# A change to a kernel

A Trainium2 kernel in raw Bass. Each change is traced through the code before it is run; then its result is given, and at the end why.

## The inputs

From the reference program:

~~~python
D_MODEL = 1024
BATCH = 1
SEQ = 1024
DEPTH = 2
N_META = 16
N_A_LAYERS = DEPTH // 2
N_B_LAYERS = DEPTH - N_A_LAYERS
POOL_WINDOWS = (2, 4, 8, 16)
N_POOL_GROUPS = len(POOL_WINDOWS)
POOL_GROUP_DIM = D_MODEL // N_POOL_GROUPS
HEAD_DIM = 64
N_Q_HEADS = D_MODEL // HEAD_DIM
N_KV_HEADS = max(1, N_Q_HEADS // 8)
GROUP = N_Q_HEADS // N_KV_HEADS
ATTN_DIM = N_Q_HEADS * HEAD_DIM
KV_DIM = N_KV_HEADS * HEAD_DIM
WINDOW = 128
BLOCK = 128
N_BUCKETS = 32
MAX_DISTANCE = 128
D_FF = (((8 * D_MODEL + 2) // 3 + 255) // 256) * 256
EPS = 1e-6
PAD_FRONT = (-N_META) % BLOCK
DEPTH_2 = 1
D_MIX = D_MODEL
D_A = D_MIX // 2
D_B = D_MIX - D_A
HEAD_A = 64
G_A = D_A // HEAD_A
HEAD_B = 64
H_B = D_B // HEAD_B
CHUNK = 128
DECAY_RANK = 64
ICLR_RANK = 64
LN_EPS = 1e-5
GN_EPS = 64e-5
ALPHA = (2 * DEPTH_2) ** 0.25
BETA = (8 * DEPTH_2) ** -0.25
N_COLS_A = 3 * D_A
N_COLS_B = 4 * D_B + DECAY_RANK + ICLR_RANK
N_COLS = N_COLS_A + N_COLS_B
_drawn_inputs = setup_inputs
def setup_inputs(seed=0):
    out = dict(first_inputs(seed))
    for name, value in second_inputs(seed + 1).items():
        if name != "x":
            out[name + "_2"] = value
    return out
def setup_inputs(seed=0):
    import zlib
    import numpy as np
    out = dict(_drawn_inputs(seed))
    spreads = {}
    factors = {'b_k': 24.984,
     'b_q': 3.522,
     'sinks': 8.0,
     'ln_v_g_2': 6.254,
     'ln_v_b_2': 28.554,
     'w_up_2': 4.854,
     'k_k_2': 25.876,
     'gn_g_2': 8.0,
     'gn_b_2': 42.921,
     'ln_b_2': 2.858,
     'b_spatial_2': 3.606}
    for name, (base, spread) in spreads.items():
        noise = np.random.default_rng([zlib.crc32(name.encode()), seed]).standard_normal(out[name].shape)
        drawn = base * np.exp(spread * noise) if base else spread * noise
        out[name] = __import__('jax').numpy.asarray(drawn.astype(out[name].dtype))
    for name, factor in factors.items():
        out[name] = (out[name] * factor).astype(out[name].dtype)
    return out
~~~

## The kernel

This version passes the check below. Parts that the changes do not touch are left out, as marked.

~~~python
import concourse.bass as bass
from concourse import mybir
from contextlib import ExitStack, contextmanager
from itertools import count, groupby
f32 = mybir.dt.float32
f32r = mybir.dt.float32r
ALU = mybir.AluOpType
ACT = mybir.ActivationFunctionType
P = 128
D = 1024
KC = D // P
SEQ = 1024
# ... lines 13 to 182 left out
def pool_stage(b, fetch, residual, store, post_gain, pre_gain, bias):
    nc, ins = b.nc, b.ins
    G = len(POOLS)
    N = len(TILES_META)
    BANDS = C_MBAND - C_BAND
    XS = 6
    with b.stage() as ctx:
# ... lines 190 to 193 left out
        xn = b.sb(ctx, "xn", [P, 2, D])
        gpost = b.sb(ctx, "gpost", [P, D])
        gpre = b.sb(ctx, "gpre", [P, D])
        scale = b.sb(ctx, "pool_scale_rows", [P, D])
# ... lines 198 to 206 left out
        tp = b.ps(ctx, "pool_tp", [P, KC, P])
# ... lines 208 to 229 left out
        with nc.Block() as block:
            @block.sync
            def _(sp):
# ... lines 233 to 237 left out
                def keep(t):
                    sp.wait_ge(s["x"], t + 1)
                    sp.dma_start(store[cols(t), :], b.Y[0:rows(t), t]).then_inc(s["stored"], 16)
# ... lines 241 to 245 left out
                sp.dma_start(scale[:, :], rows_of(ins["pool_scale"][0])).then_inc(s["weights"], 16)
                load(2)
                sp.dma_start(gpost[:, :], rows_of(post_gain)).then_inc(s["gains"], 16)
                load(3)
                sp.dma_start(gpre[:, :], rows_of(pre_gain)).then_inc(s["gains"], 16)
                sp.dma_start(b.ident[:, :], ins["cst"][:, C_ID:C_ID + P]).then_inc(s["gains"], 16)
# ... lines 252 to 260 left out
                sp.wait_ge(s["stored"], 16 * N)
# ... lines 262 to 275 left out
            def _(act):
                act.wait_ge(s["eps"], 1)
                def square(t, src, row, total, root):
# ... lines 279 to 281 left out
                    act.activation(st[0:r, row + 1, t:t + 1], st[0:r, row, t:t + 1], ACT.Sqrt, bias=b.eps[0:r], scale=1.0 / D).then_inc(s[root], 1)
# ... lines 283 to 287 left out
                for k in range(N + 5):
# ... lines 289 to 306 left out
                    if 0 <= t < N:
                        act.wait_ge(s["tp"], t + 1)
                        act.activation(placed(b.XH, t), gathered(turned(t), t), ACT.Copy).then_inc(s["xh"], 1)
# ... lines 310 to 312 left out
            def _(dve):
# ... lines 314 to 316 left out
                def low(t):
                    if 0 <= t < N:
                        dve.wait_ge(s["xh"], t + 1)
                        dve.tensor_tensor(placed(b.XL, t), gathered(turned(t), t), placed(b.XH, t).bitcast(f32), ALU.subtract).then_inc(s["xl"], 1)
                inverted(0)
                inverted(1)
                for k in range(N + 5):
# ... lines 324 to 326 left out
                    if 0 <= t < N:
                        r = rows(t)
                        dve.wait_ge(s["ss1"], t + 1)
                        dve.wait_ge(s["gains"], 48)
                        dve.tensor_tensor(b.Y[0:r, t], mx[0:r, t % 2], gpost[0:r], ALU.mult).then_inc(s["xg"], 1)
                        dve.wait_ge(s["sd1"], t + 1)
                        dve.reciprocal(st[0:r, 5, t:t + 1], st[0:r, 4, t:t + 1]).then_inc(s["r1"], 1)
                        dve.wait_ge(s["r1"], t + 1)
                        dve.wait_ge(s["xg"], t + 1)
                        dve.scalar_tensor_tensor(b.Y[0:r, t], b.Y[0:r, t], st[0:r, 5, t:t + 1], xin[0:r, t % XS], ALU.mult, ALU.add).then_inc(s["x"], 1)
                    t = k - 3
                    if 0 <= t < N:
                        r = rows(t)
                        dve.wait_ge(s["sd2"], t + 1)
                        dve.reciprocal(st[0:r, 8, t:t + 1], st[0:r, 7, t:t + 1]).then_inc(s["r2"], 1)
                        dve.wait_ge(s["r2"], t + 1)
                        if t >= 2:
                            dve.wait_ge(s["tp"], t - 1)
                        dve.scalar_tensor_tensor(xn[0:r, t % 2], b.Y[0:r, t], st[0:r, 8, t:t + 1], gpre[0:r], ALU.mult, ALU.mult).then_inc(s["xn"], 1)
# ... lines 346 to 350 left out
                    if k == 0:
                        dve.wait_ge(s["weights"], 48)
                        for c in range(2 * G):
                            dve.scalar_tensor_tensor(wraw[:, c], wraw[:, c], gmix[:, c:c + 1], scale[:, 256 * (c // 2):256 * (c // 2 + 1)], ALU.mult, ALU.mult).then_inc(s["wg"], 1)
# ... lines 355 to 362 left out
            def _(pe):
# ... lines 364 to 369 left out
                for k in range(N + 4):
# ... lines 371 to 391 left out
                    if 0 <= t < N:
                        r = rows(t)
                        if t == 0:
                            pe.wait_ge(s["gains"], 48)
                            bias.emptied(pe)
                        pe.wait_ge(s["xn"], t + 1)
                        if t == N - 3:
                            pe.wait_ge(s["pl"], N)
                        elif t > N - 3:
                            pe.wait_ge(s["xg"], t + 1)
                        elif t:
                            pe.wait_ge(s["xl"], t)
                        for f in range(KC):
                            last = pe.transpose(turned(t)[:, f, 0:r], xn[0:r, t % 2, f * P:(f + 1) * P], b.ident[0:r, 0:r])
                        last.then_inc(s["tp"], 1)
                    t = k - 1
                    if 0 <= t < N:
                        r = rows(t)
                        pe.wait_ge(s["pl"], t + 1)
                        if t >= 2:
                            pe.wait_ge(s["xg"], t - 1)
# ... lines 413 to 422 left out
class Tail:
    STEPS = 5
    def __init__(self, b, ctx, name, tiles, residual, store, post_gain, pre_gain=None, modulate=None, cols=None,
                 ready=None, junk=None, tp=None, sole=False, loads=2, slots=2, lag_2=2, lag_h=3, lag_l=None):
        self.b, self.tiles, self.residual, self.store = b, tiles, residual, store
        self.post_gain, self.pre_gain, self.modulate = post_gain, pre_gain, modulate
        self.loads, self.slots, self.N = loads, slots, len(tiles)
        self.lag_2, self.lag_h, self.lag_l = lag_2, lag_h, lag_l or slots + 2
        self.cols = cols or (lambda t: slice(tiles[t][0], tiles[t][0] + tiles[t][1]))
        self.ready = ready or (lambda eng, t: None)
        self.sole = sole
        self.rx = b.sb(ctx, name + "rx", [P, loads, D])
        self.junk = junk if junk is not None else b.sb(ctx, name + "junk", [P, D])
        self.xn = b.sb(ctx, name + "xn", [P, 2, D])
        self.gpost = b.sb(ctx, name + "gpost", [P, D])
        self.gpre = b.sb(ctx, name + "gpre", [P, D]) if pre_gain is not None else None
        self.scale = b.sb(ctx, name + "scale", [P, KC]) if modulate else None
        self.shift = b.sb(ctx, name + "shift", [P, KC]) if modulate else None
# ... lines 441 to 447 stand in the diff
        sp.dma_start(self.gpost[:, :], rows_of(self.post_gain)).then_inc(s, 16)
        self.gains = 16
        if self.gpre is not None:
            sp.dma_start(self.gpre[:, :], rows_of(self.pre_gain)).then_inc(s, 16)
            self.gains += 16
        if self.modulate:
            sp.dma_start(self.scale[:, :], self.modulate[0].rearrange("(k p) -> p k", p=P), allow_slow_non_contiguous=True).then_inc(s, 16)
            sp.dma_start(self.shift[:, :], self.modulate[1].rearrange("(k p) -> p k", p=P), allow_slow_non_contiguous=True).then_inc(s, 16)
            self.gains += 32
    def load(self, sp, t):
        r = self.tiles[t][1]
        if t >= self.loads:
            sp.wait_ge(self.s["x"], t - self.loads + 1)
        sp.dma_start(self.rx[0:r, t % self.loads], self.residual(t)).then_inc(self.s[f"rx{t % self.loads}"], 16)
    def keep(self, sp, t):
        c, r = self.tiles[t]
        sp.wait_ge(self.s["x"], t + 1)
        sp.dma_start(self.store[c:c + r, :], self.b.Y[0:r, t]).then_inc(self.s["stored"], 16)
    def sync(self, sp):
        ahead = self.loads - 1
# ... lines 468 to 473 left out
        sp.wait_ge(self.s["stored"], 16 * self.N)
    def gpsimd(self, pool):
        for t in range(0 if self.sole else self.N):
            s, r, Y = self.s, self.tiles[t][1], self.b.Y
            pool.wait_ge(s[f"rx{t % self.loads}"], 16 * (t // self.loads + 1))
            pool.wait_ge(s["xg"], t + 1)
            pool.tensor_tensor(Y[0:r, t], Y[0:r, t], self.rx[0:r, t % self.loads], ALU.add).then_inc(s["x"], 1)
    def _square(self, act, t, row, total, root):
# ... lines 482 to 484 left out
        act.activation(st[0:r, row + 1, t:t + 1], st[0:r, row, t:t + 1], ACT.Sqrt, bias=self.b.eps[0:r], scale=1.0 / D).then_inc(self.s[root], 1)
# ... lines 486 to 490 left out
    def scalar_first(self, act, t):
        if 0 <= t < self.N:
            self.ready(act, t)
            self._square(act, t, 0, "ss1", "sd1")
    def scalar_kept(self, act, t, i):
        s, st, half = self.s, self.st, slice(512, D)
        self.ready(act, t)
        act.activation(self.junk[:, half], self.b.Y[:, t, half], ACT.Square, accum_out=st[:, 6, t:t + 1]).then_inc(s["kept"], 1)
        act.wait_ge(s["kept"], i + 1)
        act.activation(st[:, 7, t:t + 1], st[:, 6, t:t + 1], ACT.Identity, bias=self.b.eps[:, :], scale=1.0 / D).then_inc(s["root"], 1)
    def scalar_late(self, act, t, bank, i):
        s, st = self.s, self.st
        act.activation(self.junk[:, 0:512], bank, ACT.Square, accum_out=st[:, 0, t:t + 1]).then_inc(s["ss1"], 1)
        act.wait_ge(s["ss1"], t + 1)
        act.wait_ge(s["root"], i + 1)
        act.activation(st[:, 1, t:t + 1], st[:, 0, t:t + 1], ACT.Sqrt, bias=st[:, 7, t:t + 1], scale=1.0 / D).then_inc(s["sd1"], 1)
    def vector_late(self, dve, t, bank, first):
        s, st, Y = self.s, self.st, self.b.Y
        dve.wait_ge(s["sd1"], t + 1)
        dve.reciprocal(st[:, 2, t:t + 1], st[:, 1, t:t + 1]).then_inc(s["r1"], 1)
        dve.wait_ge(s["r1"], t + 1)
        first(dve.scalar_tensor_tensor(Y[:, t, 0:512], bank, st[:, 2, t:t + 1], self.gpost[:, 0:512], ALU.mult, ALU.mult))
        dve.scalar_tensor_tensor(Y[:, t, 512:D], Y[:, t, 512:D], st[:, 2, t:t + 1], self.gpost[:, 512:D], ALU.mult, ALU.mult).then_inc(s["xg"], 1)
        dve.wait_ge(s[f"rx{t % self.loads}"], 16 * (t // self.loads + 1))
        dve.wait_ge(s["xg"], t + 1)
        dve.tensor_tensor(Y[:, t], Y[:, t], self.rx[:, t % self.loads], ALU.add).then_inc(s["x"], 1)
    def scalar_second(self, act, t):
        if 0 <= t < self.N and not self.modulate:
            act.wait_ge(self.s["x"], t + 1)
            self._square(act, t, 3, "ss2", "sd2")
    def scalar_scaled(self, act, t):
        s = self.s
        if 0 <= t < self.N and not self.modulate and self.gpre is None and not self.diagonal:
            r = self.tiles[t][1]
            act.wait_ge(s["r2"], t + 1)
            if t >= 2:
                act.wait_ge(s["tp"], t - 1)
            act.activation(self.xn[0:r, t % 2], self.b.Y[0:r, t], ACT.Copy, scale=self.st[0:r, 5, t:t + 1]).then_inc(s["xn"], 1)
    def scalar_high(self, act, t):
        s = self.s
        if 0 <= t < self.N:
            r = self.tiles[t][1]
            if self.modulate and t == 0:
                act.wait_ge(s["gains"], self.gains)
            if self.modulate and t >= 2:
                act.wait_ge(s["xl"], t - 1)
            for i, f in enumerate(self._halves(t)):
# ... lines 538 to 546 stand in the diff
            return self.xn[:, t % 2].rearrange("p (k t) -> p k t", t=P)[:, f]
        return self.tp[:, t % self.slots, f, 0:self.tiles[t][1]]
    def vector(self, dve, k):
        if self.sole:
            self.vector_low(dve, k - self.lag_l)
        self.vector_first(dve, k)
        if self.lag_2 == 1:
            self.vector_second(dve, k - 1)
        if not self.sole:
            self.vector_low(dve, k - self.lag_l)
        if self.lag_2 > 1:
            self.vector_second(dve, k - self.lag_2)
    def vector_first(self, dve, t):
        s, st, Y = self.s, self.st, self.b.Y
        if t == 0:
            dve.wait_ge(s["gains"], self.gains)
        if 0 <= t < self.N:
            r = self.tiles[t][1]
            self.ready(dve, t)
            dve.wait_ge(s["sd1"], t + 1)
            dve.reciprocal(st[0:r, 2, t:t + 1], st[0:r, 1, t:t + 1]).then_inc(s["r1"], 1)
            dve.wait_ge(s["r1"], t + 1)
            dve.scalar_tensor_tensor(Y[0:r, t], Y[0:r, t], st[0:r, 2, t:t + 1], self.gpost[0:r], ALU.mult, ALU.mult).then_inc(s["xg"], 1)
            if self.sole:
                dve.wait_ge(s[f"rx{t % self.loads}"], 16 * (t // self.loads + 1))
                dve.wait_ge(s["xg"], t + 1)
                dve.tensor_tensor(Y[0:r, t], Y[0:r, t], self.rx[0:r, t % self.loads], ALU.add).then_inc(s["x"], 1)
    def _halves(self, t):
        return [slice(0, KC)] if t + 1 < self.N else [slice(0, KC // 2), slice(KC // 2, KC)]
    def vector_low(self, dve, t):
        if 0 <= t < self.N:
            r, o = self.tiles[t][1], self.cols(t)
            for i, f in enumerate(self._halves(t)):
                dve.wait_ge(self.s["xh"], t + i + 1)
                dve.tensor_tensor(self.b.XL[:, f, o], self._turned(t, f), self.b.XH[:, f, o].bitcast(f32), ALU.subtract).then_inc(self.s["xl"], 1)
    def vector_second(self, dve, t):
        s, st, Y, xn = self.s, self.st, self.b.Y, self.xn
# ... lines 584 to 586 left out
        if not self.modulate:
            dve.wait_ge(s["sd2"], t + 1)
            dve.reciprocal(st[0:r, 5, t:t + 1], st[0:r, 4, t:t + 1]).then_inc(s["r2"], 1)
            if self.diagonal:
                dve.wait_ge(s["r2"], t + 1)
                if t >= 2:
                    dve.wait_ge(s["tp"], t - 1)
                dve.tensor_scalar(xn[0:r, t % 2, 0:r], self.b.ident[0:r, 0:r], st[0:r, 5, t:t + 1], None, ALU.mult).then_inc(s["xn"], 1)
            if self.gpre is not None:
                dve.wait_ge(s["r2"], t + 1)
# ... lines 597 to 602 stand in the diff
        s, r = self.s, self.tiles[t][1]
        src = self.b.Y[0:r, t] if self.modulate or self.diagonal else self.xn[0:r, t % 2]
# ... lines 605 to 611 stand in the diff
            for f in range(half.start, half.stop):
                if self.diagonal:
                    last = pe.matmul(self.tp[:, t % self.slots, f, 0:r], src[:, f * P:(f + 1) * P], self.xn[0:r, t % 2, 0:r], start=True, stop=True)
                else:
                    last = pe.transpose(self.tp[:, t % self.slots, f, 0:r], src[:, f * P:(f + 1) * P], self.b.ident[0:r, 0:r])
            last.then_inc(s["tp"], 1)
HALF_Q = NQ // 2
QUARTER = 4 * P
def strassen_ffn(b, fetch, name, layer, off, NS, make_tail, first_gain):
    nc, ins = b.nc, b.ins
    half = 512 + off // 2
    W = half // NS
    N = NQ - 2
# ... lines 625 to 632 left out
    FIRST_TILE = 1 if off else 0
    with b.stage() as ctx:
        ps = b.ps(ctx, name + "ps", [P, 8, 512])
        with ExitStack() as early:
# ... lines 637 to 645 left out
            md_odd = b.sb(early, name + "md", [P, D]) if off else None
            mt = b.sb(early, name + "mt", [P, 2, META]) if off else None
# ... lines 648 to 651 left out
        strips = b.sb(ctx, name + "strips", [P, 512]) if off else None
        Y = b.Y[:, :, :].rearrange("p t d -> p (t d)")
# ... lines 654 to 659 left out
        md = (Y[:, 15 * QUARTER:15 * QUARTER + D], md_odd[:, :]) if off else None
# ... lines 661 to 677 left out
        tp = ps[:, bank_b[0]:bank_b[0] + 4].rearrange("p (s c) (f t) -> p s (c f) t", s=2, t=P)
# ... lines 679 to 684 left out
        tail = make_tail(ctx, out_ready, tp)
# ... lines 686 to 715 left out
        AHEAD = 3
# ... lines 717 to 719 left out
        def loads(n):
# ... lines 721 to 782 left out
        LATE = range(FIRST_TILE + 4, FIRST_TILE + 8)
        kept_at = {P4_FIRST + 5 + i: i for i in range(4)}
        SPLIT_AT = P3_FIRST + 5
        with nc.Block() as block:
            @block.sync
            def _(sp):
# ... lines 789 to 927 left out
                sp.wait_ge(tail.s["stored"], 16 * tail.N)
# ... lines 929 to 946 left out
            def _(act):
# ... lines 948 to 1056 left out
                def keep_and_load(t):
                    tail.keep(act, t)
                    if t + tail.loads < tail.N:
                        tail.load(act, t + tail.loads)
# ... lines 1061 to 1065 left out
                done = {P1_FIRST + AHEAD: (P1_FIRST - 1, bank_b, 0, 0), P6_FIRST + AHEAD: (P6_FIRST - 1, bank_b, 1, 1), P3_FIRST + AHEAD: (P3_FIRST - 1, bank_a, 0, 1)}
                for n in range(BEFORE, len(steps)):
                    if n in done:
                        copies(*done[n])
                    if off and n == 7:
# ... lines 1071 to 1073 left out
                    if off and n == P1_FIRST + 2:
# ... lines 1075 to 1089 left out
                    if n in kept_at:
                        tail.scalar_kept(act, LATE[kept_at[n]], kept_at[n])
                    if n == SPLIT_AT + 1:
                        if first_gain:
                            act.wait_ge(s["first"], 1)
                        else:
                            act.wait_ge(b.s_first, 16 * b.fetched)
                        act.activation(b.first_high[:, :], b.first[:, :], ACT.Copy).then_inc(s["first"], 1)
                    step_high(n)
                for k in range(6):
                    if k < 4:
                        act.wait_ge(s["pd"], tile_done(LAST, k))
# ... lines 1102 to 1111 stand in the diff
            def _(dve):
                def classical_low():
                    for k in range(2):
                        f = slice(2 * P * k, 2 * P * (k + 1))
                        dve.wait_ge(s["chi"], k + 1)
                        dve.tensor_tensor(low[0][:, 0, f], b.first[:, f], high[0][:, 0, f].bitcast(f32), ALU.subtract).then_inc(s["clo"], 1)
                    for k in range(2):
                        f = slice(2 * P * k, 2 * P * (k + 1))
                        dve.wait_ge(s["chi"], k + 3)
                        dve.tensor_tensor(low[0][:, 6, f], raw[0][:, 6, f], high[0][:, 5, f].bitcast(f32), ALU.subtract).then_inc(s["clo"], 1)
# ... lines 1122 to 1128 left out
                def classical_hidden(q):
                    for i in range(2):
                        dve.wait_ge(s["g1"], 2 * q + i + 1)
                        dve.wait_ge(s["cls"], 4 * q + 3 + i)
                        if q:
                            dve.wait_ge(s_st[0][i], 16 * q)
                            if off:
# ... lines 1136 to 1139 left out
                def whole(out, k, i):
                    dve.tensor_tensor(out, quarter(b.XH, k, i).bitcast(f32), quarter(b.XL, k, i).bitcast(f32), ALU.add).then_inc(s["sv"], 1)
# ... lines 1142 to 1148 left out
                def made_sums(par, i, wait, a_at, b_at, c_at):
# ... lines 1150 to 1156 left out
                    dve.tensor_tensor(x[:, 2], x[:, 5], x[:, 0], ALU.add).then_inc(s["t"], 1)
# ... lines 1158 to 1171 left out
                def pair_sums(i, m):
                    dve.wait_ge(s["h"], 2 * i + 8)
                    dve.tensor_tensor(tm[:, 1, 0], tm[:, 0, 2], tm[:, 1, 2], ALU.add).then_inc(s["hs"], 1)
# ... lines 1175 to 1182 left out
                def body(i, par, m, wait=True, more=True, pair=True):
# ... lines 1184 to 1192 left out
                    dve.tensor_tensor(tm[:, par, 1], tm[:, par, 1], group(C_GROUP), ALU.add).then_inc(s["c"], 1)
# ... lines 1194 to 1200 left out
                    dve.tensor_tensor(tm[:, par, 2], tm[:, par, 2], group(a_group(par)), ALU.add).then_inc(s["c"], 1)
# ... lines 1202 to 1206 left out
                    dve.tensor_tensor(tm[:, par, 0], tm[:, par, 0], group(C_GROUP), ALU.add).then_inc(s["c"], 1)
# ... lines 1208 to 1267 left out
                def first_pair():
# ... lines 1269 to 1272 left out
                    dve.tensor_tensor(a21, a21, a22, ALU.add).then_inc(s["zs"], 1)
# ... lines 1274 to 1277 left out
                def add_out(first, banks, half_rows, feature, ev):
                    for t in range(4):
# ... lines 1280 to 1282 left out
                        dve.tensor_tensor(y, y, ps[:, banks[t]], ALU.add).then_inc(s["acc"], 1)
                def run():
                    done = {P5_FIRST + AHEAD: (P5_FIRST - 1, bank_a, 0, 0, 0), P7_FIRST + AHEAD: (P7_FIRST - 1, bank_b, 0, 1, 8), P4_FIRST + AHEAD: (P4_FIRST - 1, bank_a, 1, 1, 4)}
                    for n in range(3, len(steps)):
# ... lines 1287 to 1292 left out
                        if n in done:
                            add_out(*done[n])
# ... lines 1295 to 1307 left out
                        if n in low_at:
                            tail.vector_low(dve, low_at[n])
# ... lines 1310 to 1313 left out
                            dve.wait_ge(s["first"], 2 if first_gain else 1)
                            dve.tensor_tensor(b.first_low[:, :], b.first[:, :], b.first_high[:, :].bitcast(f32), ALU.subtract).then_inc(s["first"], 1)
                        if n + 1 < len(steps):
                            step_sums(n + 1)
                        step_low(n)
                    for n in sorted(low_at):
                        if n >= len(steps):
                            tail.vector_low(dve, low_at[n])
                    for k in range(6):
                        if k < 4:
# ... lines 1324 to 1331 stand in the diff
                run()
            @block.tensor
            def _(pe):
                def matmul3(o, wh, wl, xh, xl, first, last):
                    pe.matmul(o, wh, xh, start=first, stop=False, skip_group_check=True)
                    pe.matmul(o, wh, xl, start=False, stop=False, skip_group_check=True)
                    return pe.matmul(o, wl, xh, start=False, stop=last, skip_group_check=True)
                def classical_part(q, upper, i, ks):
                    for k in ks:
# ... lines 1341 to 1362 left out
                def classical_second():
# ... lines 1364 to 1368 left out
                    if off:
# ... lines 1370 to 1383 left out
                def product(p, par, g, fresh):
                    xh, xl = operand(p)
                    for n in range(NS):
                        t = slice(W * n, W * (n + 1))
                        for k in range(4):
                            f = slice(P * k, P * (k + 1))
                            last = matmul3(ps[:, NS * g + n, 0:W], high[par][:, p, f], low[par][:, RAW[p], f], xh[:, k, t], xl[:, k, t], fresh and k == 0, k == 3)
# ... lines 1391 to 1435 left out
                def emptied(p, t):
                    if p == "P2" and off and t >= 2:
                        pe.wait_ge(s["c"], 3 * N)
                    if p == "P1":
                        pe.wait_ge(s["c"], 3 * N)
                        pe.wait_ge(s["g2"], N)
                        if off:
# ... lines 1443 to 1456 left out
                for n in range(LAST):
# ... lines 1458 to 1470 left out
                    if n in (BOTH, BOTH + 1):
                        continue
# ... lines 1473 to 1477 left out
                    if off and n == 1:
                        meta_pair(N // 2 - 1)
                    if off and n == 7:
                        pe.wait_ge(s["strips"], 4)
                        for y in range(2):
                            if y:
                                pe.wait_ge(s["msum"], 2)
                            for x in range(2):
                                at = slice(32 * x + 64 * y, 32 * x + 64 * y + META)
                                pe.matmul(ps[0:META, bank_a[x]], b.ident[at, at], strips[at], start=(y == 0), stop=(y == 1)).then_inc(s["msum"], 1)
                for t in range(4):
                    for n in range(LAST, len(steps)):
                        if t == 0:
# ... lines 1491 to 1497 stand in the diff
        pass
    def gpsimd(self, pool):
        pass
    def scalar(self, act):
        pass
    def scalar_step(self, act, m):
        pass
    def vector(self, dve, m):
        pass
    def tensor(self, pe, m):
        pass
PIECES = KC // 2
def project_features(b, fetch, name, chunks, small, evac_act, evac_dve=None, raws=3, guests=(), banks=4, within=False, ready_split=False):
    M = len(chunks)
    units = [(m, n, c0, w) for m in range(M) for n, (c0, w) in enumerate(chunks[m][1])]
# ... lines 1513 to 1515 left out
    for m, (_, _, gain) in enumerate(chunks):
# ... lines 1517 to 1523 left out
    with b.stage(within) as ctx:
# ... lines 1525 to 1528 left out
        s = {n: b.sem(ctx, name + n) for n in ("r0", "r1", "r2", "small", "gained", "hi", "lo", "unit", "act", "dve")}
# ... lines 1530 to 1539 left out
        with b.nc.Block() as block:
# ... lines 1541 to 1633 left out
            def _(pe):
                done = s["dve"] if evac_dve else s["act"]
                for m in range(M):
# ... lines 1637 to 1640 left out
                    for us in ([of[0]] if m == 0 else [[u] for u in of[m]]):
                        for k in range(KC):
# ... lines 1643 to 1647 left out
                            for u in us:
                                _, n, c0, w = units[u]
                                if u >= banks and k == 0:
                                    pe.wait_ge(done, u - banks + 1)
                                o = pr[:, u % banks, 0:w]
                                xh, xl = b.XH[:, k, c0:c0 + w], b.XL[:, k, c0:c0 + w]
# ... lines 1654 to 1660 left out
def project_tokens(b, fetch, name, weights, parts, small, evac, on_act=False, slots=2, raws=3, make_tail=None, order=None, side=None, ready_split=False):
# ... lines 1662 to 1664 left out
    with b.stage() as ctx:
# ... lines 1666 to 1669 left out
        s = {n: b.sem(ctx, name + n) for n in ("r0", "r1", "r2", "k1", "small", "hi", "lo", "left", "unit", "out")}
        src = weights.rearrange("(k p) f -> p k f", p=P)
        tail = make_tail(ctx, lambda eng, t: eng.wait_ge(s["out"], (parts - 1) * NT + t + 1)) if make_tail else None
# ... lines 1673 to 1675 left out
        with b.nc.Block() as block:
# ... lines 1677 to 1702 left out
            def _(act):
                def split(c, first=0, end=NP):
                    for i in range(c * NP + first, c * NP + end):
# ... lines 1706 to 1715 left out
                        if c >= slots:
                            if k + 2 < KC:
                                act.wait_ge(s["left"], (NP - 1) * (c - slots) + k // 2 + 1)
                            else:
                                act.wait_ge(s["unit"], NT * (c - slots + 1))
                        act.activation(wH[:, c % slots, k:k + 2], raw[:, i % raws], ACT.Copy).then_inc(s["hi"], 1)
# ... lines 1722 to 1742 left out
            def _(dve):
                def split(c, first=0, end=NP):
                    for i in range(c * NP + first, c * NP + end):
# ... lines 1746 to 1752 left out
                        dve.tensor_tensor(wL[:, c % slots, k:k + 2], raw[:, i % raws], wH[:, c % slots, k:k + 2].bitcast(f32), ALU.subtract).then_inc(s["lo"], 1)
# ... lines 1754 to 1777 left out
            def _(pe):
                def product(c, t, k):
# ... lines 1780 to 1783 left out
                    xh, xl = (x[:, k, P * t:P * (t + 1)] for x in (b.XH, b.XL))
# ... lines 1785 to 1841 left out
    def tensor(self, pe):
        pe.wait_ge(self.s_in, 32)
        pe.wait_ge(self.s_neg, 1)
        pe.matmul(self.pb, self.rel[:, :], self.hot[:, :], start=True, stop=True).then_inc(self.s_g, 1)
# ... lines 1846 to 1866 left out
class AdaGuest(Guest):
    def __init__(self, b, ctx, rows, end):
        self.b, self.rows, self.end = b, rows, end
        Y = b.Y[:, :, :].rearrange("p t d -> p (t d)")
# ... lines 1871 to 1899 left out
    def vector(self, dve, m):
        s = self.s
        if 1 <= m <= KC:
# ... lines 1903 to 1909 left out
            dve.scalar_tensor_tensor(self.acc, self.w[k % 2], self.cs[:, k:k + 1], self.acc, ALU.mult, ALU.add).then_inc(s["sum"], 1)
        if m == self.end:
            for c in range(6):
                dve.wait_ge(s["mm"], c + 1)
                dve.tensor_scalar(self.w[0][0:1, 512 * c:512 * (c + 1)], self.pm[:, c % 2], 1.0 if c // 2 == 1 else 0.0, None, ALU.add).then_inc(s["row"], 1)
    def tensor(self, pe, m):
        s = self.s
        if m == self.end:
            pe.wait_ge(s["zero"], 2)
            pe.wait_ge(s["sum"], KC)
            for c in range(6):
                if c >= 2:
                    pe.wait_ge(s["row"], c - 1)
                pe.matmul(self.pm[:, c % 2], self.ones[:, :], self.acc[:, 512 * c:512 * (c + 1)], start=True, stop=True).then_inc(s["mm"], 1)
# ... lines 1924 to 1946 left out
    def tensor(self, pe, m):
        if m == 4:
            pe.wait_ge(self.kv, self.keys + 3)
            pe.wait_ge(self.s["zero"], 3)
        if 4 <= m < 7:
            if m > 4:
                pe.wait_ge(self.s["moved"], m - 4)
            for i in range(3):
                t = 3 * (m - 4) + i
                last = pe.transpose(self.tv[:, i], self.VT[:, P * t:P * (t + 1)], self.b.ident[:, :])
            last.then_inc(self.s["turned"], 1)
# ... lines 1958 to 1961 left out
def attention_stage(b, KT, V, QT, bias_rows, sinks):
# ... lines 1963 to 1965 left out
    with b.stage() as ctx:
# ... lines 1967 to 1972 left out
        tp = b.ps(ctx, "attn_tp", [P, 2, 4, P])
        op = b.ps(ctx, "op", [P, 2, 512])
        s = {n: b.sem(ctx, "attn_" + n) for n in ("qk", "max", "less", "exp", "rd", "pn", "tp", "pT", "pv", "xh", "xl", "mask")}
# ... lines 1976 to 1980 left out
        with nc.Block() as block:
            @block.tensor
            def _(pe):
                for k in range(LAST):
# ... lines 1985 to 1995 left out
                    if 3 <= k < U + 3:
# ... lines 1997 to 2003 left out
                        last.then_inc(s["tp"], 1)
                    if 4 <= k < U + 4:
# ... lines 2006 to 2008 left out
                        if u >= 2:
                            pe.wait_ge(s["xl"], u - 1)
# ... lines 2011 to 2016 left out
            def _(dve):
# ... lines 2018 to 2020 left out
                for k in range(LAST):
                    if k < U:
# ... lines 2023 to 2031 left out
                        for e in range(2):
                            h = 2 * p + e
                            dve.tensor_tensor_reduce(out=lg[:, p, e, 0:2 * P], in0=qk[:, k % 2, e, 0:2 * P], in1=bias_rows[:, h], scale=-1.0, scalar=less[:, h:h + 1],
                                                     op0=ALU.add, op1=ALU.min, accum_out=nm[:, i, e:e + 1]).then_inc(s["max"], 1)
# ... lines 2036 to 2042 left out
                    if k >= 5:
                        u = k - 5
                        n, p, _ = unit(u)
                        dve.wait_ge(s["xh"], u + 1)
                        o = (slice(None), p, slice(P * n, P * (n + 1)))
                        dve.tensor_tensor(b.XL[o], op[:, u % 2, 0:P], b.XH[o].bitcast(f32), ALU.subtract).then_inc(s["xl"], 1)
# ... lines 2049 to 2056 left out
            def _(act):
                for k in range(1, LAST):
                    if k < U + 1:
# ... lines 2060 to 2063 left out
                        if u >= 4:
                            act.wait_ge(s["tp"], u - 3)
                            act.wait_ge(s["rd"], u - 3)
                        for e in range(2):
                            act.wait_ge(s["max"], 2 * u + e + 1)
                            act.activation(pr[:, i, e], lg[:, u % NP, e], ACT.Exp, bias=nm[:, i, e:e + 1], scale=-1.0, accum_out=den[:, i, e:e + 1]).then_inc(s["exp"], 1)
                    if 3 <= k < U + 3:
                        u = k - 3
                        act.wait_ge(s["tp"], u + 1)
                        if u >= 2:
                            act.wait_ge(s["pv"], u - 1)
                        act.activation(pT[:, u % 2], tp[:, u % 2], ACT.Copy).then_inc(s["pT"], 1)
                    if 4 <= k < U + 4:
# ... lines 2077 to 2079 left out
                        act.activation(b.XH[:, p, P * n:P * (n + 1)], op[:, u % 2, 0:P], ACT.Copy).then_inc(s["xh"], 1)
def fetch_gate(b, sp, layer):
    b.fetch_first(sp, b.ins["w_gate_up"][layer][0][:, 0:4])
def layer1_mixer(b, residual_out, x1, ada_rows, bias_table):
    ins = b.ins
    with b.stage() as ctx:
# ... lines 2086 to 2090 left out
        with b.stage() as c2:
# ... lines 2092 to 2107 left out
            def evac(act, m, n, c0, w, bank, _, u):
# ... lines 2109 to 2118 left out
                if m == 2 and n == 0:
                    act.activation(bq8[:, :], bq[:, :], ACT.Copy, scale=HD ** -0.5).then_inc(s_bq, 1)
# ... lines 2121 to 2133 left out
class SpatialGate:
# ... lines 2135 to 2160 left out
    def scalar(self, act, c):
        if c == 1:
            act.wait_ge(self.s["eps"], 1)
            act.wait_ge(self.s["chain"], 4)
            act.activation(self.st[:, 3], self.st[:, 2], ACT.Sqrt, bias=self.eps[:, :], scale=1.0 / HD).then_inc(self.s["sd"], 1)
# ... lines 2166 to 2195 left out
    def tensor(self, pe, t):
        s = self.s
        if t == self.FIRST:
            pe.wait_ge(s["mask"], 1)
            pe.wait_ge(s["vn"], 1)
        for g in self.HALF.get(t, ()):
            if g >= 4:
                pe.wait_ge(s["o"], g - 3)
            pe.matmul(self.vm[:, g % 4], self.ws[:, g], self.V[:, :, HD * g:HD * (g + 1)], start=True, stop=True).then_inc(s["mm"], 1)
# ... lines 2205 to 2373 left out
    def tensor(self, pe, m):
        s, gp = self.s, self.gp
        if 2 <= m < 6:
            c = m - 2
            pe.wait_ge(s["in"], 176)
            pe.wait_ge(s["th"], 1)
            if c:
                pe.wait_ge(s["rate"], 2 * c)
                pe.wait_ge(s["added"], 2 * c)
            for h in range(2):
                t = 2 * c + h
                pe.matmul(gp[:, 2 * h], self.low[0:HD, P * t:P * (t + 1)], self.up[0:HD], start=True, stop=True)
                mm = pe.matmul(gp[:, 2 * h + 1], self.up[HD:P, P * c:P * (c + 1)], self.low[HD:P, 512 * h:512 * (h + 1)], start=True, stop=True)
            mm.then_inc(s["pair"], 1)
        if 4 <= m < 8:
            c = m - 4
            pe.wait_ge(s["sq"], c + 1)
            if c:
                pe.wait_ge(s["sd"], c)
            for j in range(4):
                mm = pe.matmul(gp[32 * j:32 * (j + 1), 4, 0:256], self.ind[:, :], self.sq[c % 2][:, 256 * j:256 * (j + 1)], start=True, stop=True)
            mm.then_inc(s["ind"], 1)
        if 6 <= m < 10:
            c = m - 6
            pe.wait_ge(s["rn"], c + 1)
            if c:
                pe.wait_ge(s["kk"], c)
            else:
                pe.wait_ge(s["rate"], 8)
                pe.wait_ge(s["added"], 8)
            for j in range(4):
                x = slice(32 * j, 32 * j + 2)
                mm = pe.matmul(gp[:, j, 0:256], self.back[x], self.rn[c % 2][x], start=True, stop=True)
            mm.then_inc(s["back"], 1)
        if 10 <= m < 14:
            c = m - 10
            pe.wait_ge(s["rk"], c + 1)
            pe.wait_ge(s["kk"], 4)
            if c >= 2:
                pe.wait_ge(s["bv"], 2 * (c - 1))
            for h in range(2):
                mm = pe.matmul(gp[:, 2 * (c % 2) + h], self.blk[:, :], self.staged[c % 2][:, 512 * h:512 * (h + 1)], start=True, stop=True)
            mm.then_inc(s["sum"], 1)
# ... lines 2417 to 2456 left out
def recurrence_stage(b, PB, kk, ab, lw, tris, later):
# ... lines 2458 to 2462 left out
    with b.stage() as ctx:
# ... lines 2464 to 2479 left out
        S = b.sb(ctx, "S", [P, 4, H])
# ... lines 2481 to 2532 left out
        with nc.Block() as block:
# ... lines 2534 to 2565 left out
            def _(act):
# ... lines 2567 to 2602 left out
                def kept(t):
# ... lines 2604 to 3010 left out
def join_stage(b, PB, a):
    nc = b.nc
    gate = PB[:, 12:16]
    with b.stage() as ctx:
        tp = b.ps(ctx, "join_tp", [P, 2, 4, P])
# ... lines 3016 to 3049 left out
        self.rx = b.sb(ctx, "fin_x", [P, self.XS, 512])
# ... lines 3051 to 3063 left out
        s, N = self.s, len(self.pieces)
# ... lines 3065 to 3115 left out
            dve.scalar_tensor_tensor(sd[:, 2, k:k + 1], self.mv[:, k, 0:1], -1.0, sd[:, 1, k:k + 1], ALU.mult, ALU.mult).then_inc(s["shift"], 1)
    def tensor(self, pe, t):
        pass
# ... lines 3119 to 3147 left out
def program(nc, ins, out):
    with ExitStack() as ctx:
# ... lines 3150 to 3152 left out
        with ExitStack() as first, ExitStack() as early:
# ... lines 3154 to 3168 left out
            ada_rows = nc.dram_tensor("ada_rows", [1, 3 * D], f32, kind="Internal").ap()
            layer1_mixer(b, b.res[1], b.res[2], ada_rows, bias_table)
            x3, x4 = b.res[2], b.res[3]
            shift, scale1 = (ada_rows[0, D * i:D * (i + 1)] for i in range(2))
# ... lines 3173 to 3185 left out
~~~

## The check

Each version is built for the chip and then run in the instruction-level simulator with its race detector on. The run must end, and the outputs must be finite and agree with the reference within bounds. A version can fail by a data race, a semaphore race, a deadlock, NaN or inf, wrong values, a read of memory that it has not written, or a refusal by the build. The simulator fills memory that was never written with NaN and refuses most reads of bytes that still belong to an earlier tile.

## Change 1, to the kernel above

~~~diff
--- before.py
+++ after.py
@@ -441,7 +441,7 @@
         self.st = b.sb(ctx, name + "st", [P, 8, 9])
         self.diagonal = sole and modulate is None and pre_gain is None
         self.tp = tp if tp is not None else b.ps(ctx, name + "tp", [P, slots, KC, P])
-        names = [f"rx{i}" for i in range(loads)] + ["gains", "ss1", "sd1", "r1", "xg", "x", "ss2", "sd2", "r2", "xn", "tp", "xf", "xh", "xl", "stored", "kept", "root"]
+        names = [f"rx{i}" for i in range(loads)] + ["gains", "ss1", "sd1", "r1", "xg", "x", "ss2", "sd2", "r2", "xn", "tp", "xf", "xh", "xl", "stored", "kept", "root", "xd"]
         self.s = {n: b.sem(ctx, name + n) for n in names}
     def load_gains(self, sp):
         s = self.s["gains"]
@@ -538,9 +538,14 @@
                 act.wait_ge(s["tp"], t + i + 1)
                 if self.modulate:
                     for k in range(f.start, f.stop):
+                        if t >= self.N - 4 and k >= 6:
+                            continue
+                        if t >= self.N - 4 and k == 4:
+                            act.wait_ge(s["xd"], 2 * (t - self.N + 5))
                         act.activation(self.xn[:, t % 2, P * k:P * (k + 1)], self.tp[:, t % self.slots, k, 0:r], ACT.Identity,
                                        bias=self.shift[:, k:k + 1], scale=self.scale[:, k:k + 1]).then_inc(s["xf"], 1)
-                    act.wait_ge(s["xf"], KC * t + f.stop)
+                    late = max(0, t - (self.N - 4))
+                    act.wait_ge(s["xf"], KC * t + f.stop - 2 * late - (2 if t >= self.N - 4 and f.stop == KC else 0))
                 act.activation(self.b.XH[:, f, self.cols(t)], self._turned(t, f), ACT.Copy).then_inc(s["xh"], 1)
     def _turned(self, t, f):
         if self.modulate:
@@ -597,6 +602,14 @@
                 if t >= 2:
                     dve.wait_ge(s["tp"], t - 1)
                 dve.scalar_tensor_tensor(xn[0:r, t % 2], Y[0:r, t], st[0:r, 5, t:t + 1], self.gpre[0:r], ALU.mult, ALU.mult).then_inc(s["xn"], 1)
+    def vector_scaled(self, dve, t):
+        s = self.s
+        if t >= 2:
+            dve.wait_ge(s["xl"], t - 1)
+        dve.wait_ge(s["tp"], t + len(self._halves(t)))
+        for k in range(6, KC):
+            dve.tensor_scalar(self.xn[:, t % 2, P * k:P * (k + 1)], self.tp[:, t % self.slots, k], self.scale[:, k:k + 1], self.shift[:, k:k + 1],
+                              ALU.mult, ALU.add).then_inc(s["xd"], 1)
     def half(self, dve, c, t, out):
         pass
     def tensor(self, pe, t):
@@ -605,7 +618,11 @@
         pe.wait_ge(s["x" if self.modulate else "xn"], t + 1)
         if t >= self.slots:
             if self.modulate:
-                pe.wait_ge(s["xf"], KC * (t - self.slots + 1))
+                done = t - self.slots + 1
+                late = max(0, done - (self.N - 4))
+                pe.wait_ge(s["xf"], KC * done - 2 * late)
+                if late:
+                    pe.wait_ge(s["xd"], 2 * late)
             else:
                 pe.wait_ge(s["xl"], t - self.slots + 1)
         for half in self._halves(t):
@@ -1102,10 +1119,9 @@
                         tail.scalar_late(act, LATE[k], ps[:, bank_a[k]], k)
                     if 1 <= k < 5:
                         tail.scalar_second(act, LATE[k - 1])
-                    if off == 0 and 1 <= k < 5:
-                        tail.scalar_high(act, LATE[k - 1])
-                    if 1 <= k < 5:
                         keep_and_load(LATE[k - 1])
+                    if off == 0 and k >= 2:
+                        tail.scalar_high(act, LATE[k - 2])
                     if off and k >= 2:
                         tail.scalar_high(act, LATE[k - 2])
             @block.vector
@@ -1324,8 +1340,10 @@
                             tail.vector_late(dve, LATE[k], ps[:, bank_a[k]], lambda made: made.then_inc(s["last"], 1))
                         if 1 <= k < 5:
                             tail.vector_second(dve, LATE[k - 1])
+                        if off == 0 and k >= 2:
+                            tail.vector_low(dve, LATE[k - 2])
                         if off == 0 and 1 <= k < 5:
-                            tail.vector_low(dve, LATE[k - 1])
+                            tail.vector_scaled(dve, LATE[k - 1])
                         if off and k >= 2:
                             tail.vector_low(dve, LATE[k - 2])
                 feed()
@@ -1491,7 +1509,9 @@
                             pe.wait_ge(s["l2"], split_at[n + 1])
                         mm = tile(n, t, bank_a[t], False, n == len(steps) - 1)
                     mm.then_inc(s["pd"], 1)
-                for t in LATE:
+                    if off == 0 and t == 2:
+                        tail.tensor(pe, LATE[0])
+                for t in LATE[1 if off == 0 else 0:]:
                     tail.tensor(pe, t)
 class Guest:
     def sync(self, sp, m):
~~~

### Trace

1. The hunks, in order.
   - Names list: one new semaphore, `xd`, for every Tail.
   - `scalar_high`: with `modulate` and t >= N-4, ACT skips k = 6 and 7, waits on `xd` before k = 4, and uses new `xf` totals.
   - `vector_scaled`: new DVE code that reads `tp` chunks 6 and 7 and `scale`/`shift`, writes `xn`, and increments `xd`.
   - `Tail.tensor`: new `xf` totals plus an `xd` wait before a `tp` slot is reused.
   - FFN ACT loop: for `off == 0`, `scalar_high` moves from k-1 to k-2, behind `keep_and_load`.
   - FFN DVE loop: `vector_low` moves to k-2, and `vector_scaled` runs at k-1.
   - FFN PE loop: `tail.tensor(LATE[0])` moves between the t = 2 and t = 3 products.

2. Constants. With `off == 0`, `FIRST_TILE` is 0, so `LATE` is 4..7. With 1024 tokens in tiles of 128, N = 8, N-4 = 4 and r = 128. `tp` is four banks of `bank_b`, rearranged so that each of two slots holds two banks: chunks 0–3 in the first, 4–7 in the second.

3. ACT's `xf` totals. Tiles 0–3 give 8 each, 32 in all; tiles 4–7 give 6 each.
   - t = 4: 32 + 8 - 0 - 2 = 38, and 32 + 6 = 38.
   - t = 5: 40 + 8 - 2 - 2 = 44.
   - t = 6: 48 + 8 - 4 - 2 = 50.
   - t = 7, first half: 56 + 4 - 6 = 54, which is 50 + 4. Second half: 56 + 8 - 6 - 2 = 56, which is 50 + 6.

   Every total equals what ACT itself has issued by then.

4. `xd` totals. DVE gives two per tile. ACT waits for 2*(t-8+5), that is 2, 4, 6, 8 for t = 4..7. Each is the total after that tile's `vector_scaled`, and only DVE increments it.

5. PE slot reuse.
   - Tile 4: done = 3, so `xf` >= 24.
   - Tile 5: `xf` >= 32.
   - Tile 6: done = 5, late = 1, so `xf` >= 38 and `xd` >= 2.
   - Tile 7: `xf` >= 44 and `xd` >= 4.

   Each covers both readers of the slot's previous tile, ACT's six chunks and DVE's two.

6. Do ACT and DVE meet in one PSUM bank? The Trainium skill's PSUM page says that two engines reading one bank and quadrant at the same time collide, even at disjoint columns. Chunks 4, 5 (ACT) and 6, 7 (DVE) share a bank. `if t >= self.N - 4 and k == 4: act.wait_ge(s["xd"], ...)` puts ACT's reads of chunks 4 and 5 after both DVE reads. While DVE reads that bank, ACT can be only in chunks 0–3, the other bank of the slot, or elsewhere. The collision does not arise.

7. Can PE write where DVE reads? DVE waits for `tp` >= t + len(halves): 5, 6, 7, and 9 for t = 7. Tiles 0–6 give one increment and tile 7 two, nine in all, so DVE starts after the tile's last transpose. The next tile goes to the other slot. For tile 7 ACT may read chunks 0–3 after `tp` = 8 while PE writes 4–7, but in separate banks.

8. `xn` slots. `vector_scaled(4)` writes `xn` slot 0, last used by tile 2. It waits for `xl` >= 3; tile 2's `vector_low` had waited for that tile's `xh`, so both readers are finished. For t = 5, 6, 7 the waits are 4, 5, 6, the same rule. ACT writes columns of k = 0..5 and DVE those of 6 and 7: disjoint. ACT's copy to `XH` reads all eight chunks, but for t = 4..6 it follows the `xd` wait; for t = 7 the first half reads only 0–3, and the second half follows its wait. DVE's `vector_low` reads DVE's own `xn` writes after `xh`, which ACT raised after that `xd` wait. DVE's DRAIN alone would not make this safe, but the semaphore chain does.

9. `scale` and `shift` are new to DVE. Does DVE know their loads have landed? ACT waits for `gains` at t = 0 before any `xh`. DVE's `xl` >= 3 needs its own low passes, which waited for `xh`. The loads are ordered. Both scalars are `[P, 1]` of one dtype and the input is a single PSUM tensor, which DVE may read; the output is SBUF. `mult` then `add` gives tp*scale + shift, ACT's Identity formula.

10. Deadlock, run by trip.
    - PE after t = 2 waits for `x` >= 5: DVE k = 0 supplies it, needing ACT's `scalar_late(4)` and the t = 0 product, already issued. It does not need the t = 3 product.
    - DVE k = 1: `vector_late(5)` needs ACT k = 1; `vector_scaled(4)` needs `tp` 5, given by that transpose.
    - ACT k = 2: late(6) needs the t = 2 product; keep(5) needs `x` 6 from DVE k = 1; high(4) needs `xd` 2 from DVE k = 1.
    - DVE k = 2: late(6) needs only ACT's late(6); low(4) needs `xh` 5; scaled(5) needs `tp` 6, for which PE needs the t = 3 product, `x` 6 and `xf` 32.
    - ACT k = 3: late(7), keep(6) on `x` 7, high(5) on `xd` 4.
    - DVE k = 3: late(7), low(5) on `xh` 6, scaled(6) on `tp` 7, for which PE needs `xf` 38, `xd` 2 and `x` 7.
    - ACT k = 4: keep(7), high(6) on `xd` 6. DVE k = 4: low(6), scaled(7) on `tp` 9, for which PE needs `xf` 44, `xd` 4 and `x` 8.
    - k = 5: ACT high(7) finds `xd` 8; DVE low(7) takes `xh` 8 and 9.

    No circle appears.

11. The moved `keep_and_load` waits for `x` >= t + 1 in `keep`, and its load waits for the same add that reads the `rx` slot. With `off` nonzero, keep already stood before high(k-2); that order is unchanged.

12. The early transpose removes one order: `high(4)` formerly followed all products through `tp`; now it can overlap the t = 3 product. Does that product read what `high(4)` or `scaled(4)` writes? `xn` is the Tail's own buffer. `XH` at tile 4's columns is the open point, since the body of `tile` and its operand placement are left out. Tiles 5–7 still follow that product. Products go to `bank_a`, the transpose to `bank_b`, so the t = 3 accumulation keeps its bank.

13. Does the `off == 0` tail have `modulate`? Its construction is left out; `shift, scale1` from `ada_rows` beside `x3` indicate it. The semaphore total cannot be formed; growth is one per Tail.

14. Weighing. Counts, banks, slots and the wait graph close on printed lines. The riskiest new access is DVE's PSUM read beside ACT's in the second bank of a slot, closed by the `xd` wait at k = 4. The remaining doubt is `high(4)` writing `XH` under the last product. The forecast is that the version passes.

Verdict before the run: it passes the check (chance of passing: 83 in 100).

### Result

The version passed the check. It also gave the right result on a Trainium2 chip.

## Why change 1 passed

A near version failed with a data race:

~~~text
PsumBankConflict: PSUM bank conflict (core 0): Activation READ(f1ps) and the earlier DVE READ(f1ps) both use PSUM bank 4, partitions 0-31, and nothing orders them: the earlier instruction is DVE instruction #1618 and engine Activation is only synchronized with DVE instructions through #1617.
[cut]
~~~

From that version to this one:

~~~diff
--- before.py
+++ after.py
@@ -539,12 +539,12 @@
                 if self.modulate:
                     for k in range(f.start, f.stop):
-                        if t >= self.N - 4 and k % 4 == 3:
+                        if t >= self.N - 4 and k >= 6:
                             continue
+                        if t >= self.N - 4 and k == 4:
+                            act.wait_ge(s["xd"], 2 * (t - self.N + 5))
                         act.activation(self.xn[:, t % 2, P * k:P * (k + 1)], self.tp[:, t % self.slots, k, 0:r], ACT.Identity,
                                        bias=self.shift[:, k:k + 1], scale=self.scale[:, k:k + 1]).then_inc(s["xf"], 1)
                     late = max(0, t - (self.N - 4))
-                    act.wait_ge(s["xf"], KC * t + f.stop - 2 * late - (f.stop // 4 if t >= self.N - 4 else 0))
-                    if t >= self.N - 4:
-                        act.wait_ge(s["xd"], 2 * late + f.stop // 4)
+                    act.wait_ge(s["xf"], KC * t + f.stop - 2 * late - (2 if t >= self.N - 4 and f.stop == KC else 0))
                 act.activation(self.b.XH[:, f, self.cols(t)], self._turned(t, f), ACT.Copy).then_inc(s["xh"], 1)
     def _turned(self, t, f):
@@ -607,10 +607,8 @@
         if t >= 2:
             dve.wait_ge(s["xl"], t - 1)
-        for i, f in enumerate(self._halves(t)):
-            dve.wait_ge(s["tp"], t + i + 1)
-            for k in range(f.start, f.stop):
-                if k % 4 == 3:
-                    dve.tensor_scalar(self.xn[:, t % 2, P * k:P * (k + 1)], self.tp[:, t % self.slots, k], self.scale[:, k:k + 1], self.shift[:, k:k + 1],
-                                      ALU.mult, ALU.add).then_inc(s["xd"], 1)
+        dve.wait_ge(s["tp"], t + len(self._halves(t)))
+        for k in range(6, KC):
+            dve.tensor_scalar(self.xn[:, t % 2, P * k:P * (k + 1)], self.tp[:, t % self.slots, k], self.scale[:, k:k + 1], self.shift[:, k:k + 1],
+                              ALU.mult, ALU.add).then_inc(s["xd"], 1)
     def half(self, dve, c, t, out):
         pass
~~~

The easiest place to break is the PSUM bank that holds chunks 4 to 7 of a late tile, because ACT reads 4 and 5 there while DVE reads 6 and 7. The Trainium skill's PSUM page gives the rule: two engines must not access one bank and quadrant at once, read against read included, even at disjoint columns.

DVE's `for k in range(6, KC)` keeps it out of the bank of chunks 0 to 3. ACT's `if t >= self.N - 4 and k == 4: act.wait_ge(s["xd"], 2 * (t - self.N + 5))` asks for 2, 4, 6, 8 on tiles 4 to 7, the totals after both DVE reads. The waits in `Tail.tensor` on `xf` and `xd` keep PE off a slot until both readers are done.

The near version split by `k % 4 == 3`, so DVE read chunks 3 and 7, one in each bank. ACT read chunks 0 to 2 and 4 to 6 and waited on `xd` only after the activations, before the `XH` copy. The message fits: ACT and DVE reads of `f1ps`, bank 4, unordered, with ACT synchronized only through DVE #1617 while the read is #1618. The message does not name the chunks; a chunk 3 read against an ACT chunk read of that bank is likely.

The trace in hindsight. The forecast was right. Step 6 decided it: the two engines share only the bank of chunks 4 to 7, and the `k == 4` wait puts DVE's reads first. Steps 3 to 5 recount correctly: `xf` 38, 44, 50, 54 and 56; `xd` 2, 4, 6, 8; slot reuse at 24, 32, 38 and 44.

Two remarks are false in part, without changing the forecast. Step 5 says that each wait covers ACT's six chunks and DVE's two; for tiles 4 and 5 the slot's previous tiles are 2 and 3, whose eight chunks ACT alone reads. Step 10 says that DVE's late(6) needs only ACT's late(6); `vector_late` also waits for that tile's `rx` load, which itself waits only for the add of an earlier tile, so no circle follows.

Step 12 left `XH` at tile 4's columns open because `tile` is not printed, and step 13 inferred `modulate` and could not total the semaphores. The simulator run settles that the build accepted the kernel and that no race was reported there. The chip gave the right result in its own run.

To carry over. When part of a PSUM evacuation moves from ACT to DVE, map each chunk to its bank and check that a wait stands before the first access by the second engine to any shared bank, not merely before the results are used.
